# Deeper, split gather ring for the last token block's expert rows in the peer down phase, with re-paced gathers on the Pool queue

A Trainium2 kernel in raw Bass, reviewed for correctness before it was run.

## The reference

~~~python
import jax, jax.numpy as jnp
from jax import lax
import numpy as np
D_MODEL = 1024
BATCH = 1
SEQ = 512
DEPTH = 1
EPS = 1e-6
NEG_INF = -1e30
N_ATTN_HEADS = 8
ATTN_HEAD_DIM = 64
ATTN_V_DIM = 2 * ATTN_HEAD_DIM
QK_WIDTH = N_ATTN_HEADS * 2 * ATTN_HEAD_DIM
ATTN_WIDTH = N_ATTN_HEADS * ATTN_V_DIM
ROT_DIM = ATTN_HEAD_DIM // 4
ROPE_THETA = 500000.0
Q_BLOCK = 128
POOL_WINDOWS = (2, 4, 8, 16)
N_POOL_GROUPS = len(POOL_WINDOWS)
POOL_WIDTH = D_MODEL
POOL_GROUP_DIM = POOL_WIDTH // N_POOL_GROUPS
IN_WIDTH = 2 * QK_WIDTH + ATTN_WIDTH + POOL_WIDTH
N_BRANCHES = 2
N_MOD = 6
PEER_HEADS = 8
N_KEYS = 128
N_EXPERTS = N_KEYS * N_KEYS
PEER_QUERY_DIM = 256
PEER_HALF = PEER_QUERY_DIM // 2
PEER_TOPK = 16
PEER_TOKEN_BLOCK = 128
kernel_name = "hybrid_pool_diffattn_peer_block"
def rms_norm(x, gain):
    xf = x.astype(jnp.float32)
    y = xf * lax.rsqrt(jnp.mean(xf * xf, axis=-1, keepdims=True) + EPS)
    return (y * gain.astype(jnp.float32)).astype(x.dtype)
def rope_partial(t, cos, sin):
    half = ROT_DIM // 2
    c = cos[:, :, None, None, :]
    s = sin[:, :, None, None, :]
    t1 = t[..., :half].astype(jnp.float32)
    t2 = t[..., half:ROT_DIM].astype(jnp.float32)
    rot = jnp.concatenate([t1 * c - t2 * s, t2 * c + t1 * s], axis=-1).astype(t.dtype)
    return jnp.concatenate([rot, t[..., ROT_DIM:]], axis=-1)
def causal_multiscale_pool(xp):
    S = xp.shape[1]
    xf = xp.astype(jnp.float32)
    cs = jnp.cumsum(xf, axis=1)
    t = jnp.arange(S)
    outs = []
    for g, w in enumerate(POOL_WINDOWS):
        csg = cs[:, :, g]
        lag = jnp.pad(csg, ((0, 0), (w, 0), (0, 0)))[:, :S]
        cnt = jnp.minimum(t + 1, w).astype(jnp.float32)[None, :, None]
        outs.append((csg - lag) / cnt - xf[:, :, g])
    return jnp.stack(outs, axis=2).astype(xp.dtype)
def diff_attention(q, k, v, lam):
    S = q.shape[1]
    scale = ATTN_HEAD_DIM ** -0.5
    outs = []
    for i in range(S // Q_BLOCK):
        lo, hi = i * Q_BLOCK, (i + 1) * Q_BLOCK
        qb, kb, vb = q[:, lo:hi], k[:, :hi], v[:, :hi]
        s = jnp.einsum('bqhcd,bkhcd->bhcqk', qb, kb).astype(jnp.float32) * scale
        mask = (lo + jnp.arange(Q_BLOCK))[:, None] >= jnp.arange(hi)[None, :]
        p = jax.nn.softmax(jnp.where(mask, s, NEG_INF), axis=-1)
        a = p[:, :, 0] - lam * p[:, :, 1]
        outs.append(jnp.einsum('bhqk,bkhd->bqhd', a.astype(vb.dtype), vb))
    return jnp.concatenate(outs, axis=1)
def _peer_block(hb, ib, gb, down, up):
    u = down[ib]
    pre = jnp.einsum('td,thkd->thk', hb, u).astype(jnp.float32)
    w = (gb * jax.nn.gelu(pre, approximate=False)).astype(hb.dtype)
    return jnp.einsum('thk,thkd->td', w, up[ib])
def peer(h, w_query, sub_keys, down, up):
    B, S, D = h.shape
    T = B * S
    hf = h.reshape(T, D)
    q = (hf @ w_query).reshape(T, PEER_HEADS, 2, PEER_HALF)
    s = jnp.einsum('thpd,pkd->thpk', q, sub_keys).astype(jnp.float32)
    sv, si = lax.top_k(s, PEER_TOPK)
    cand = (sv[:, :, 0, :, None] + sv[:, :, 1, None, :]).reshape(T, PEER_HEADS, PEER_TOPK * PEER_TOPK)
    cand_idx = (si[:, :, 0, :, None] * N_KEYS + si[:, :, 1, None, :]).reshape(T, PEER_HEADS, PEER_TOPK * PEER_TOPK)
    top_s, top_pos = lax.top_k(cand, PEER_TOPK)
    idx = jnp.take_along_axis(cand_idx, top_pos, axis=-1)
    g = jax.nn.softmax(top_s, axis=-1)
    nb = T // PEER_TOKEN_BLOCK
    out = lax.map(
        lambda a: _peer_block(a[0], a[1], a[2], down, up),
        (hf.reshape(nb, PEER_TOKEN_BLOCK, D),
         idx.reshape(nb, PEER_TOKEN_BLOCK, PEER_HEADS, PEER_TOPK),
         g.reshape(nb, PEER_TOKEN_BLOCK, PEER_HEADS, PEER_TOPK)))
    return out.reshape(B, S, D)
def setup_inputs(seed: int = 0) -> dict:
    key = jax.random.key(seed)
    ks = jax.random.split(key, 26)
    f32 = jnp.float32
    D, L = D_MODEL, DEPTH
    def nrm(k, shape, scale):
        return jax.random.normal(k, shape, f32) * scale
    return {
        'x': nrm(ks[0], (BATCH, SEQ, D), 1.0),
        'c': nrm(ks[1], (BATCH, D), 1.0),
        'positions': jax.random.randint(ks[2], (BATCH, 1), 0, 4096, jnp.int32) + jnp.arange(SEQ, dtype=jnp.int32)[None, :],
        'norm_mix_gain': 1.0 + nrm(ks[3], (L, D), 0.05),
        'norm_ffn_gain': 1.0 + nrm(ks[4], (L, D), 0.05),
        'w_ada': nrm(ks[5], (L, D, N_MOD * D), D ** -0.5),
        'b_ada': nrm(ks[6], (L, N_MOD * D), 0.02),
        'w_in': nrm(ks[7], (L, D, IN_WIDTH), D ** -0.5),
        'w_gate': nrm(ks[8], (L, D, N_BRANCHES * D), D ** -0.5),
        'b_gate': nrm(ks[9], (L, N_BRANCHES * D), 0.02),
        'pool_w': nrm(ks[10], (L, N_POOL_GROUPS, POOL_GROUP_DIM, POOL_GROUP_DIM), POOL_GROUP_DIM ** -0.5),
        'pool_scale': 1.0 + nrm(ks[11], (L, POOL_WIDTH), 0.1),
        'lambda_q1': nrm(ks[12], (L, ATTN_HEAD_DIM), 0.1),
        'lambda_k1': nrm(ks[13], (L, ATTN_HEAD_DIM), 0.1),
        'lambda_q2': nrm(ks[14], (L, ATTN_HEAD_DIM), 0.1),
        'lambda_k2': nrm(ks[15], (L, ATTN_HEAD_DIM), 0.1),
        'attn_subln_gain': 1.0 + nrm(ks[16], (L, ATTN_WIDTH), 0.05),
        'w_branch_pool': nrm(ks[17], (L, POOL_WIDTH, D), POOL_WIDTH ** -0.5),
        'w_branch_attn': nrm(ks[18], (L, ATTN_WIDTH, D), ATTN_WIDTH ** -0.5),
        'w_out': nrm(ks[19], (L, D, D), D ** -0.5),
        'peer_w_query': nrm(ks[20], (L, D, PEER_HEADS * PEER_QUERY_DIM), D ** -0.5),
        'peer_sub_keys': nrm(ks[21], (L, 2, N_KEYS, PEER_HALF), PEER_HALF ** -0.5),
        'peer_down': nrm(ks[22], (L, N_EXPERTS, D), D ** -0.5),
        'peer_up': nrm(ks[23], (L, N_EXPERTS, D), 0.3),
        'final_norm_gain': 1.0 + nrm(ks[24], (D,), 0.05),
    }
def reference(x, c, positions, norm_mix_gain, norm_ffn_gain, w_ada, b_ada, w_in, w_gate, b_gate,
              pool_w, pool_scale, lambda_q1, lambda_k1, lambda_q2, lambda_k2, attn_subln_gain,
              w_branch_pool, w_branch_attn, w_out, peer_w_query, peer_sub_keys, peer_down, peer_up,
              final_norm_gain):
    B, S, D = x.shape
    inv_freq = ROPE_THETA ** (-jnp.arange(0, ROT_DIM, 2, dtype=jnp.float32) / ROT_DIM)
    ang = positions.astype(jnp.float32)[..., None] * inv_freq
    cos, sin = jnp.cos(ang), jnp.sin(ang)
    c_act = jax.nn.silu(c)
    for l in range(DEPTH):
        mod = (c_act @ w_ada[l] + b_ada[l]).reshape(B, N_MOD, D)
        shift_m, scale_m, gate_m, shift_f, scale_f, gate_f = [mod[:, i, None, :] for i in range(N_MOD)]
        h = rms_norm(x, norm_mix_gain[l]) * (1.0 + scale_m) + shift_m
        proj = h @ w_in[l]
        q, k, v, xp = jnp.split(proj, [QK_WIDTH, 2 * QK_WIDTH, 2 * QK_WIDTH + ATTN_WIDTH], axis=-1)
        pooled = causal_multiscale_pool(xp.reshape(B, S, N_POOL_GROUPS, POOL_GROUP_DIM))
        ya = jnp.einsum('bsgc,gcd->bsgd', pooled, pool_w[l]).reshape(B, S, POOL_WIDTH) * pool_scale[l]
        y_pool = ya @ w_branch_pool[l]
        lam_init = 0.8 - 0.6 * float(np.exp(-0.3 * l))
        lam = (jnp.exp(jnp.sum(lambda_q1[l] * lambda_k1[l]).astype(jnp.float32))
               - jnp.exp(jnp.sum(lambda_q2[l] * lambda_k2[l]).astype(jnp.float32)) + lam_init)
        qh = rope_partial(q.reshape(B, S, N_ATTN_HEADS, 2, ATTN_HEAD_DIM), cos, sin)
        kh = rope_partial(k.reshape(B, S, N_ATTN_HEADS, 2, ATTN_HEAD_DIM), cos, sin)
        vh = v.reshape(B, S, N_ATTN_HEADS, ATTN_V_DIM)
        o = diff_attention(qh, kh, vh, lam)
        o = rms_norm(o, attn_subln_gain[l].reshape(N_ATTN_HEADS, ATTN_V_DIM)) * (1.0 - lam_init)
        y_attn = o.reshape(B, S, ATTN_WIDTH) @ w_branch_attn[l]
        gates = jax.nn.sigmoid(h @ w_gate[l] + b_gate[l]).reshape(B, S, N_BRANCHES, D)
        merged = gates[:, :, 0] * y_pool + gates[:, :, 1] * y_attn
        x = x + gate_m * (merged @ w_out[l])
        h2 = rms_norm(x, norm_ffn_gain[l]) * (1.0 + scale_f) + shift_f
        x = x + gate_f * peer(h2, peer_w_query[l], peer_sub_keys[l], peer_down[l], peer_up[l])
    return rms_norm(x, final_norm_gain)
_drawn_inputs = setup_inputs
def setup_inputs(seed=0):
    import zlib
    import numpy as np
    out = dict(_drawn_inputs(seed))
    spreads = {}
    factors = {'b_gate': 8.0,
     'lambda_q1': 3.389,
     'lambda_q2': 8.0,
     'lambda_k2': 3.013,
     'attn_subln_gain': 3.405,
     'norm_ffn_gain': 3.048}
    for name, (base, spread) in spreads.items():
        noise = np.random.default_rng([zlib.crc32(name.encode()), seed]).standard_normal(out[name].shape)
        drawn = base * np.exp(spread * noise) if base else spread * noise
        out[name] = __import__('jax').numpy.asarray(drawn.astype(out[name].dtype))
    for name, factor in factors.items():
        out[name] = (out[name] * factor).astype(out[name].dtype)
    return out
~~~

## The kernel before

This version passed the check below.

Parts that the change does not touch are left out, as marked.

~~~python
import concourse.bass as bass
from concourse import mybir
from contextlib import ExitStack
import numpy as np
P = 128
D = 1024
S = 512
KT = D // P
TB = S // P
CH = 256
HEADS = 8
HD = 64
ROT = 16
WINDOWS = (2, 4, 8, 16)
PADW = 16
NKEYS = 128
PH = 8
TOPK = 16
EPS = 1e-6
LAM_INIT = 0.8 - 0.6 * float(np.exp(-0.3 * 0))
DTB = 3
DT = DTB * P
ET = 128
UN = 16
BT = 8
GC = 16
GG = 8
DN0 = 20
DNA = 16
DNB = 20
DN = DNA + DNB
DR = 3
EXP_AT = 11
ROWS = 44
NEG = -3.0e38
MASKED = -1.0e30
MAGIC = 12582912.0
TWO_PI = (6.28125, 0.0019350051879882812, 3.0199157663446332e-07)
PI_BELOW = 3.1415925
C_ID, C_ROT, C_MASK, C_FREQ, C_INV, C_IOTA = 0, 128, 256, 384, 385, 401
C_W = 401 + 128
K_C, K_BADA, K_BGATE, K_PSCALE, K_GMIX, K_GFFN, K_SUBLN = 0, 8, 56, 72, 80, 88, 96
K_W = 104
STAGES = (("xp", 4), ("gateA", 4), ("pool", 1), ("branchP", 4), ("gateB", 4), ("q", 4), ("k", 4),
          ("v", 4), ("branchA", 4), ("out", 4), ("query", 8))
def chunk_plan():
    return [(s, c) for s, n in STAGES for c in range(n)]
CHUNKS = chunk_plan()
FIRST = {s: CHUNKS.index((s, 0)) for s, _ in STAGES}
def stream_plan():
    order = [("ada", j, r) for j in range(2) for r in range(4)]
    late = [("ada", j, r) for j in range(2, 6) for r in range(4)]
    for n in range(len(CHUNKS)):
        order.append(("w", n))
        if n >= FIRST["pool"] - 3 and late:
            order.append(late.pop(0))
    return order
STREAM = stream_plan()
AT = {item: n for n, item in enumerate(STREAM)}
RAW_SLOTS = 3
def after_batch(b):
    first = DNA + b + b // 4
    return [first] + ([first + 1] if b % 4 == 3 else [])
def rows_of_batch(b):
    return list(range(2 * b, 2 * b + 2)) if b < 4 else list(range(3 * b - 4, 3 * b - 1))
def tile_plan():
    tiles = []
    for s, c in CHUNKS:
        if s == "pool":
            tiles += [(s, n, "dve") for n in range(8)]
        elif s == "v":
            tiles += [(s, c * TB + tb, "act") for tb in range(TB)]
        else:
            who = "dve" if s in ("branchP", "branchA", "out") else "act"
            tiles += [(s, 2 * c + n, who) for n in range(2)]
    tiles += [("score", n, "act") for n in range(16)]
    tiles += [("h2tok", n, "dve") for n in range(2)]
    tiles += [("x1tok", n, "act") for n in range(8)]
    tiles += [("gaterow", n, "dve") for n in range(2)]
    return tiles
TILES = tile_plan()
TILE_AT = {(k, i): n for n, (k, i, _) in enumerate(TILES)}
def emptied(kind, index):
    n = TILE_AT[kind, index]
    who = TILES[n][2]
    return who, sum(1 for t in TILES[:n + 1] if t[2] == who)
def layer(nc, consts, chans, rows, xT_d, pos_d, subk_d, ada_d, wdram, downT, down, up, gmat, ged, x1d, gated, out):
    f32, f32r = mybir.dt.float32, mybir.dt.float32r
    i32, u32 = mybir.dt.int32, mybir.dt.uint32
    ALU, ACT, AX = mybir.AluOpType, mybir.ActivationFunctionType, mybir.AxisListType
    with ExitStack() as ctx:
        def sem(name):
            return ctx.enter_context(nc.semaphore(name))
        region = ctx.enter_context(nc.sbuf_tensor("region_base", [P, 1], f32))
        base = 64
        taken = [0]
        def place(name, shape, dt, kb):
            lead = int(kb * 1024) - base
            with ExitStack() as tmp:
                if lead > 0:
                    tmp.enter_context(nc.sbuf_tensor(name + "_lead", [P, lead // 4], f32))
                t = tmp.enter_context(nc.sbuf_tensor(name, shape, dt))
            return t
        low = [0.25]
        def small(name, shape, dt=f32):
# ... lines 106 to 108 left out
            assert low[0] <= 12, low[0]
            return t
        cst = small("cst", [P, C_W])
        chan = small("chan", [P, K_W])
# ... lines 113 to 162 left out
        rms1 = place("rms1", [P, S], f32, 205)
        prob = place("prob", [P, 2, 2, S], f32, 68)
        comb = place("comb", [P, 2, S], f32, 76)
        combT = place("combT", [P, 2, S], f32, 80)
        rms_o = place("rms_o", [P, 2, S], f32, 68)
        sqo = place("sqo", [P, HEADS, S], f32, 84)
        tmpo = place("tmpo", [P, KT, S], f32, 132)
        x1T = place("x1T", [P, KT, S], f32, 132)
        h2T = place("h2T", [P, KT, S], f32, 148)
        q2T = place("q2T", [P, 2 * PH, S], f32, 68)
        s_all = place("s_all", [P, TB, 2 * PH, NKEYS], f32, 12)
        oh_eq = place("oh_eq", [P, 2, 2, BT, P], f32r, 60)
        gstage = place("gstage", [P, 2, ET, GC], f32, 44)
        ohI_hi = place("ohI_hi", [P, 2, BT, P], f32r, 76)
        ohI_lo = place("ohI_lo", [P, 2, BT, P], f32r, 84)
        s_cur = place("s_cur", [P, 2 * PH, NKEYS], f32, 132)
        s_left = place("s_left", [P, 2 * PH, NKEYS], f32, 140)
        cand_left = place("cand_left", [P, PH, TOPK * TOPK], f32, 140)
        onehot = place("onehot", [P, PH, TOPK, TOPK], f32, 140)
        dot_junk = place("dot_junk", [P, D], f32, 140)
        cand = place("cand", [P, PH, TOPK, TOPK], f32, 148)
        draw = place("draw", [P, DR, D], f32, 156)
        dhi = place("dhi", [P, DR, KT, P], f32r, 168)
        dlo = [place(f"dlo{n}", [P, KT, P], f32r, kb) for n, kb in enumerate((92, 96, 185))]
        d_ring = place("d_ring", [P, 2, D], f32, 36)
        x1stage = place("x1stage", [P, TB, D], f32, 164)
        uraw = place("uraw", [P, 4, D], f32, 20)
        uhi = place("uhi", [P, 4, D], f32r, 44)
        ulo = place("ulo", [P, 4, D], f32r, 60)
        gein = place("gein", [P, 4, DT], f32, 76)
        wf = place("wf", [P, 2, DT], f32, 82)
        w_hi = place("w_hi", [P, 4, DT], f32r, 85)
        w_lo = place("w_lo", [P, 4, DT], f32r, 91)
        gtile = place("gtile", [P, 2, DT // GC, GG * GC], f32, 100)
        zeros = place("zeros", [P, S], f32r, 124)
        gain_row = place("gain_row", [P, D], f32, 128)
        u_ring = place("u_ring", [P, 8, D], f32, 148)
        yrow = place("yrow", [P, TB, D], f32, 132)
        x1tok = place("x1tok", [P, TB, D], f32, 164)
        bias_row = place("bias_row", [P, D], f32, 132)
        at = [181.0]
        def scratch(name, shape, dt=f32):
            t = place(name, shape, dt, at[0])
            at[0] += ((int(np.prod(shape[1:])) * 4 + 63) // 64) * 64 / 1024
            assert at[0] <= 207, at
            return t
        h2row = scratch("h2row", [P, D])
        gate_row = scratch("gate_row", [P, D])
        idx3 = scratch("idx3", [P, P + UN], i32)
        assert 3 * ROWS <= P + UN
        share3 = scratch("share3", [P, P])
        picked = scratch("picked", [P, 3, P])
# ... lines 215 to 230 left out
        at = [204.5]
        pre3 = scratch("pre3", [P, 3 * ROWS])
        pre_s = scratch("pre_s", [P, ROWS])
        idxd = scratch("idxd", [P, ROWS], i32)
        gel3 = scratch("gel3", [P, P])
        wexp = scratch("wexp", [P, P])
# ... lines 237 to 241 left out
        bank = ctx.enter_context(nc.psum_tensor("bank", [P, 8, S], f32))
# ... lines 243 to 286 left out
        exp_done = sem("exp_done")
        picked_ready = sem("picked_ready")
        pickT_ready = sem("pickT_ready")
        pickTs_ready = sem("pickTs_ready")
# ... lines 291 to 294 left out
        g_stored = [sem(f"g_stored{n}") for n in range(2)]
        idx_ready = sem("idx_ready")
        draw_in = [sem(f"draw_in{n}") for n in range(DR)]
        uraw_in = [sem(f"uraw_in{n}") for n in range(4)]
        dhi_ready = sem("dhi_ready")
        dlo_ready = sem("dlo_ready")
        pre_done = sem("pre_done")
        ge_ready = sem("ge_ready")
        ge_stored = [sem(f"ge_stored{n}") for n in range(2)]
        ge_in = [sem(f"ge_in{n}") for n in range(4)]
        uhi_ready = sem("uhi_ready")
        ulo_ready = sem("ulo_ready")
        g_in = [sem(f"g_in{n}") for n in range(2)]
        g_free = sem("g_free")
        up_done = sem("up_done")
        wf_ready = sem("wf_ready")
        whi_ready = sem("whi_ready")
        wlo_ready = sem("wlo_ready")
        zeros_ready = sem("zeros_ready")
        psum_done = sem("psum_done")
        idxd_ready = sem("idxd_ready")
        idxc_ready = sem("idxc_ready")
        pool_step = sem("pool_step")
        dve_step = sem("dve_step")
        d_in = [sem(f"d_in{n}") for n in range(2)]
        u_in = [sem(f"u_in{n}") for n in range(8)]
        dot_done = sem("dot_done")
        sum_done = sem("sum_done")
        pre3_ready = sem("pre3_ready")
        gel3_ready = sem("gel3_ready")
        rows_free = sem("rows_free")
        x1b_in = sem("x1b_in")
        y_ready = sem("y_ready")
        ss_ready = sem("ss_ready")
        out_ready = sem("out_ready")
        out_stored = sem("out_stored")
        block = ctx.enter_context(nc.Block())
        def wait_emptied(eng, kind, index):
            who, n = emptied(kind, index)
            eng.wait_ge(act_emptied if who == "act" else dve_emptied, n)
        def raw_arrived(eng, n):
            eng.wait_ge(raw_in[n % RAW_SLOTS], 16 * (n // RAW_SLOTS + 1))
        def raw_w(n):
            return raw[:, AT["w", n] % RAW_SLOTS, :].rearrange("p (k n) -> p k n", k=KT)
        N_OP = dict(norm1=0, pooled=8, ya=16, o=24, merged=32, norm2=40)
        N_MEAN = dict(norm1=0, o=1, norm2=1 + HEADS)
        UNITS = [(h, qb) for h in range(HEADS) for qb in range(TB)]
        @block.sync
        def _(sp):
            sp.dma_start(cst[:, :], consts).then_inc(const_in, 16)
            sp.dma_start(chan[:, :], chans).then_inc(const_in, 16)
            sp.dma_start(xT[:, :, :], xT_d).then_inc(xT_in, 16)
            for n, item in enumerate(STREAM):
                if n >= RAW_SLOTS:
                    sp.wait_ge(raw_free, n - RAW_SLOTS + 1)
                if item[0] == "ada":
                    src = ada_d[item[1], item[2]]
                else:
                    src = wdram[CHUNKS[item[1]][0]][CHUNKS[item[1]][1]]
                sp.dma_start(raw[:, n % RAW_SLOTS, :], src).then_inc(raw_in[n % RAW_SLOTS], 16)
# ... lines 355 to 368 left out
            def load_down(i, j):
                sp.wait_ge(dlo_ready, i + 1)
                sp.dma_start(draw[:, (j + 1) % DR, :], downT[bass.ds(i, 1)].rearrange("a p n -> (a p) n"))\
                  .then_inc(draw_in[(j + 1) % DR], 16)
            for i in range(DN0):
# ... lines 374 to 381 left out
            def load_up(i, slot):
                sp.wait_ge(ulo_ready, i + 1)
                sp.dma_start(uraw[:, slot, :], up[bass.ds(i * P, P), :]).then_inc(uraw_in[slot], 16)
            for n in range(2):
                sp.wait_ge(ge_stored[n], 16 * ET // 2)
# ... lines 387 to 390 left out
            with sp.Fori(0, ET // UN) as it:
                for e in range(UN):
                    if e % GG == 0:
                        half = e // GG
                        sp.wait_ge(g_free, 2 * it + half + 1)
                        sp.dma_start(gtile[:, half],
                                     gmat[:, :, bass.ds(it * UN + e, GG), :]
                                     .rearrange("c p i t -> p c (i t)")).then_inc(g_in[half], 16)
                    sp.wait_ge(wf_ready, it * UN + e + 1)
                    sp.dma_start(gein[:, e % 4, :],
                                 ged[bass.ds(it * UN + e, 1)].rearrange("a p n -> (a p) n"))\
                      .then_inc(ge_in[e % 4], 16)
                    load_up(it * UN + e, e % 4)
# ... lines 404 to 415 left out
        def _(pe):
            def mm3(dst, lhi, llo, rhi, rlo, first, last):
                pe.matmul(dst, lhi, rhi, start=first, stop=False)
                pe.matmul(dst, lhi, rlo, start=False, stop=False)
                return pe.matmul(dst, llo, rhi, start=False, stop=last)
            def free_bank(t):
                if t >= 4:
# ... lines 423 to 452 left out
            def attention():
                def scores(u):
                    h, qb = UNITS[u]
                    par, n = u % 2, (qb + 1) * P
                    if u >= 2:
                        pe.wait_ge(prob_ready, 2 * (u - 1))
                    else:
                        wait_emptied(pe, "v", 4 * TB - 1)
                    for c in range(2):
# ... lines 462 to 465 left out
                def values(u):
                    h, qb = UNITS[u]
                    pe.wait_ge(trs_ready, u + 1)
                    if qb == 0 and h >= 2:
                        pe.wait_ge(o_ready, h - 1)
                    for kb in range(qb + 1):
                        last = pe.matmul(bank[:, 6 + h % 2, qb * P:(qb + 1) * P],
                                         v_t[:, kb, h * P:(h + 1) * P],
                                         combT[:, u % 2, kb * P:(kb + 1) * P],
                                         start=(kb == 0), stop=(kb == qb))
                    last.then_inc(pv_ready, 1)
                pe.wait_ge(rot_used, 2 * HEADS)
                scores(0)
                scores(1)
                for u, (h, qb) in enumerate(UNITS):
                    pe.wait_ge(comb_ready, u + 1)
                    if u >= 2:
                        pe.wait_ge(trs_ready, u - 1)
                    for kb in range(qb + 1):
                        last = pe.transpose(bank[:, 4 + u % 2, kb * P:(kb + 1) * P],
                                            comb[:, u % 2, kb * P:(kb + 1) * P], ident)
                    last.then_inc(tr_ready, 1)
                    if u + 2 < len(UNITS):
# ... lines 489 to 498 left out
            t = 0
            for n, (stage, c) in enumerate(CHUNKS):
                if n in ada_before:
                    ada_columns(ada_before[n])
# ... lines 503 to 527 left out
                elif stage == "v":
                    for tb in range(TB):
# ... lines 530 to 535 left out
                        t += 1
                else:
                    for m in range(2):
                        free_bank(t)
# ... lines 540 to 561 left out
            pe.wait_ge(h2_ready, 8)
            for src, tiles in ((h2T, [6, 7]), (x1T, list(range(8)))):
                for n in tiles:
                    tb, half = n // 2, n % 2
# ... lines 566 to 588 left out
            with pe.Fori(0, DTB) as tb:
                for j in range(DNA):
                    down_products(tb * DN + DN0 + j, DN0 + j)
                pe.wait_ge(picked_ready, tb + 1)
                for n in range(3):
                    last = pe.transpose(bank[:, 4, n * P:(n + 1) * P], picked[:, n, :], ident)
# ... lines 595 to 631 left out
        def _(act):
# ... lines 633 to 776 left out
            act.sem_inc(ge_ready, 2)
            def down_hi(j, tb=None):
                slot, use = (j + 1) % DR, (j + DR) // DR if (j + 1) % DR else (j + 1) // DR
                act.wait_ge(draw_in[slot], 16 * use if tb is None else tb * (16 * DN // DR) + 16 * use)
                act.activation(dhi[:, slot].rearrange("p a b -> p (a b)"), draw[:, slot, :], ACT.Copy)\
                   .then_inc(dhi_ready, 1)
            def down_tile(i, j, tb=None):
                act.wait_ge(pre_done, i + 1)
                if j >= 2:
                    act.wait_ge(ge_stored[j % 2], 16 * (j // 2) if tb is None
                                else tb * (16 * DN // 2) + 16 * (j // 2))
                act.activation(ge[:, j % 2, :], bank[:, 6 + j % 2, 0:DT], ACT.Gelu)\
# ... lines 789 to 851 left out
        def _(dve):
# ... lines 853 to 900 left out
            def inverse_root(n, dst=rms1[:, :]):
                dve.wait_ge(root_ready, n + 1)
                dve.reciprocal(dst, dst)
                dve.drain()
            def lo_part(dst, src, hi, count, scalar=None, op=ALU.add):
                dve.wait_ge(ahi_ready, count)
                if scalar is None:
                    ins = dve.tensor_tensor(dst, src, hi.bitcast(f32), ALU.subtract)
                else:
                    ins = dve.scalar_tensor_tensor(dst, src, scalar, hi.bitcast(f32), op, ALU.subtract)
                return ins.then_inc(alo_ready, 1)
            dve.memset(ones[:, :], 1.0)
            dve.memset(eps_t[:, :], EPS)
# ... lines 914 to 925 left out
            for k in range(KT):
                dve.scalar_tensor_tensor(tmp1[:, k, :], xT[:, k, :], scaleA[:, k:k + 1], rms1[:, :],
                                         ALU.mult, ALU.mult).then_inc(part_ready, 1)
            dve.sem_inc(root_used, 1)
            follow(0)
            for k in range(KT):
# ... lines 932 to 935 left out
            dve.drain()
            dve.sem_inc(pads, 1)
            dve.wait_ge(pos_in, 48)
            ang, turns = rope_w[:, 0, :], rope_w[:, 1, :]
            dve.tensor_copy(turns, pos_i[:, :])
            dve.drain()
            dve.tensor_scalar(ang, turns, cst[:, C_FREQ:C_FREQ + 1], None, ALU.mult)
            dve.drain()
            for n, shift in ((0, 0.0), (1, 0.25)):
                arg = rope_w[:, 2 + n, :]
                dve.tensor_scalar(turns, ang, 1.0 / (2 * np.pi), shift, ALU.mult, ALU.add)
                dve.drain()
                dve.tensor_scalar(turns, turns, MAGIC, None, ALU.add)
                dve.drain()
                dve.tensor_scalar(turns, turns, -MAGIC, None, ALU.add)
                dve.drain()
                dve.scalar_tensor_tensor(arg, turns, -TWO_PI[0], ang, ALU.mult, ALU.add)
# ... lines 953 to 956 left out
                if n:
                    dve.tensor_scalar(arg, arg, np.pi / 2, None, ALU.add)
                    dve.drain()
                dve.tensor_scalar(arg, arg, PI_BELOW, -PI_BELOW, ALU.min, ALU.max).then_inc(sin_arg, 1)
                dve.drain()
            for n in range(2):
# ... lines 963 to 965 left out
                dve.drain()
            dve.sem_inc(lam_arg, 1)
            dve.wait_ge(lam_exp, 1)
            dve.tensor_tensor(neglam[:, :], lamt[:, 3:4], lamt[:, 2:3], ALU.subtract)
            dve.drain()
            dve.tensor_scalar(neglam[:, :], neglam[:, :], -LAM_INIT, None, ALU.add)
            def pooling(i):
                w = WINDOWS[i // 2]
# ... lines 974 to 993 left out
            def attention():
                def maxima(u):
# ... lines 996 to 1003 left out
                    dve.drain()
                    dve.tensor_scalar(att_bias[:, par, :], att_max[:, par, :], -(HD ** -0.5), None, ALU.mult)\
                       .then_inc(max_ready, 1)
                maxima(0)
                maxima(1)
                for u, (h, qb) in enumerate(UNITS):
                    par, n = u % 2, (qb + 1) * P
                    dve.wait_ge(prob_ready, 2 * (u + 1))
# ... lines 1012 to 1017 left out
                    dve.tensor_scalar(comb[:, par, 0:n], prob[:, par, 1, 0:n], att_neg[:, par:par + 1],
                                      None, ALU.mult)
                    dve.drain()
                    dve.scalar_tensor_tensor(comb[:, par, 0:n], prob[:, par, 0, 0:n],
# ... lines 1022 to 1025 left out
                for h in range(HEADS):
# ... lines 1027 to 1030 left out
                    dve.drain()
                    dve.sem_inc(root_used, 1)
                    dve.tensor_scalar(tmpo[:, h, :], tmpo[:, h, :], 1.0 - LAM_INIT, None, ALU.mult)\
                       .then_inc(part_ready, 1)
                    dve.drain()
                    lo_part(r1_lo[:, h, :], tmpo[:, h, :], r1_hi[:, h, :], 24 + h + 1)
            for n, (stage, c) in enumerate(CHUNKS):
                if n + 1 < len(CHUNKS):
                    follow(n + 1)
# ... lines 1040 to 1044 left out
                elif stage == "pool":
                    for i in range(8):
# ... lines 1047 to 1049 left out
                        dve.drain()
                        dve.sem_inc(dve_emptied, 1)
                elif stage == "branchP":
                    for m in range(2):
# ... lines 1054 to 1058 left out
                elif stage in ("q", "k") or (stage == "v" and c == 0):
                    done = 2 * (n - FIRST["q"])
                    for r in range(max(0, done - 2), done):
                        dve.wait_ge(rot_ready, r + 1)
                        if r == 0:
                            dve.wait_ge(sin_done, 2)
                        dst = (qT if r < HEADS else kT)[:, r % HEADS, :]
                        dve.tensor_tensor(q_tmp[:, 0, :], q_raw[:, r % 2, :], rope_cos[:, :], ALU.mult)
                        dve.tensor_tensor(q_tmp[:, 1, :], bank[:, 4 + r % 2, :], rope_sin[:, :], ALU.mult)
# ... lines 1068 to 1082 left out
                elif stage == "out":
                    if c == 0:
                        dve.wait_ge(xR_in, 16)
                    for m in range(2):
# ... lines 1087 to 1097 left out
                        if i == KT - 1:
                            dve.sem_inc(x1sq_ready, 1)
                    if c == 3:
                        dve.scalar_tensor_tensor(scaleF[:, :], modc[:, 32:40], 1.0,
# ... lines 1102 to 1109 left out
                        for k in range(KT):
                            dve.tensor_scalar(h2T[:, k, :], h2T[:, k, :], modc[:, 24 + k:25 + k], None,
                                              ALU.add).then_inc(h2_ready, 1)
            for n in range(2):
# ... lines 1114 to 1139 left out
            def route(n):
# ... lines 1141 to 1150 left out
                dve.tensor_tensor(logit[:, :, :], best[:, :, :],
                                  best[:, :, 0:1].broadcast_to([P, PH, TOPK]), ALU.subtract)\
                   .then_inc(logit_ready, 1)
                dve.tensor_scalar(best_ab[:, 0], best_at[:, :, :], 4, None, ALU.logical_shift_right)
                dve.tensor_scalar(best_ab[:, 1], best_at[:, :, :], TOPK - 1, None, ALU.bitwise_and)
                dve.drain()
                dve.tensor_copy(best_f[:, :, :, :], best_ab[:, :, :, :])
# ... lines 1158 to 1161 left out
                                      ALU.is_equal)
                    dve.drain()
                    dve.tensor_tensor(onehot[:, :], onehot[:, :],
                                      top_f[:, :, x].unsqueeze(2).broadcast_to(grid), ALU.mult)
                    dve.drain()
                    dve.tensor_reduce(picked[:, x, :].rearrange("p (a b) -> p a b", a=PH), onehot[:, :],
                                      AX.X, ALU.add)
                    dve.drain()
                dve.wait_ge(exp_done, n + 1)
                dve.tensor_reduce(expsum[:, :], expo[:, :, :], AX.X, ALU.add)
                dve.drain()
                dve.reciprocal(expsum[:, :], expsum[:, :])
                dve.drain()
                return dve.tensor_tensor(picked[:, 2, :].rearrange("p (a b) -> p a b", a=PH),
                                         expo[:, :, :], expsum[:, :].unsqueeze(2)
                                         .broadcast_to([P, PH, TOPK]), ALU.mult)
            dve.wait_ge(cur_ready, 1)
            route(0)
            dve.drain()
            dve.scalar_tensor_tensor(idx3[:, 0:P], picked[:, 0, :], float(NKEYS), picked[:, 1, :],
                                     ALU.mult, ALU.add)
            dve.tensor_copy(share3[:, :], picked[:, 2, :])
            dve.drain()
            dve.sem_inc(idx_ready, 1)
            dve.sem_inc(dot_done, 2)
            with dve.Fori(0, DTB) as tb:
                dve.wait_ge(cur_ready, tb + 2)
                dve.sem_inc(dve_step, 1)
                route(tb + 1).then_inc(picked_ready, 1)
                dve.wait_ge(pickTs_ready, tb + 1)
                dve.tensor_tensor(gT_lo[:, :], bank[:, 4, 2 * P:3 * P], gT_hi[:, :].bitcast(f32),
                                  ALU.subtract)
                dve.drain()
                for b in range(P // BT):
                    par, t0 = b % 2, b * BT
                    pair = [P, 2, BT, P]
                    dve.wait_ge(gmm, tb * (P // BT) + b + 1)
                    dve.tensor_tensor(oh_eq[:, par], ijT[:, :, t0:t0 + BT].unsqueeze(3).broadcast_to(pair),
                                      iota.unsqueeze(1).unsqueeze(1).broadcast_to(pair), ALU.is_equal)
                    dve.drain()
                    for dst, g in ((ohI_hi, gT_hi), (ohI_lo, gT_lo)):
                        last = dve.tensor_tensor(dst[:, par], oh_eq[:, par, 0].bitcast(f32),
                                                 g[:, t0:t0 + BT].bitcast(f32).unsqueeze(2)
                                                 .broadcast_to([P, BT, P]), ALU.mult)
                    last.then_inc(oh_ready, 1)
                    for k in rows_of_batch(b):
                        dve.wait_ge(d_in[k % 2], tb * (8 * ROWS) + 16 * (k // 2 + 1))
                        dve.tensor_tensor_reduce(out=dot_junk[:, :], in0=d_ring[:, k % 2, :],
                                                 in1=h2row[:, :], scale=1.0, scalar=0.0, op0=ALU.mult,
                                                 op1=ALU.add, accum_out=pre_s[:, k:k + 1])\
                           .then_inc(dot_done, 1)
                        dve.drain()
                dve.tensor_copy(pre3[:, bass.ds(tb * ROWS, ROWS)], pre_s[:, :])
                dve.drain()
            dve.sem_inc(pre3_ready, 1)
            dve.sem_inc(rows_free, 1)
            dve.wait_ge(pre_done, ET)
            dve.memset(zeros[:, :].bitcast(f32), 0.0)
            dve.memset(accum[:, :], 0.0)
            dve.drain()
            for s_, n in ((zeros_ready, 1), (wf_ready, 4), (ulo_ready, 4), (g_free, 2), (sum_done, 8)):
                dve.sem_inc(s_, n)
            def up_lo(n, slot):
                dve.wait_ge(uhi_ready, n + 1)
                dve.tensor_tensor(ulo[:, slot, :], uraw[:, slot, :], uhi[:, slot, :].bitcast(f32),
                                  ALU.subtract).then_inc(ulo_ready, 1)
            up_lo(0, 0)
            dve.wait_ge(gel3_ready, 1)
            dve.tensor_tensor(wexp[:, :], gel3[:, :], share3[:, :], ALU.mult)
            dve.drain()
            with dve.Fori(0, ET // UN) as it:
                dve.tensor_copy(wexp_s[:, :], wexp[:, bass.ds(it * UN, UN)])
                dve.drain()
                for e in range(UN):
# ... lines 1236 to 1251 left out
                    if e % GG == GG - 1:
                        dve.sem_inc(g_free, 1)
            dve.drain()
            dve.wait_ge(x1b_in, 48)
            dve.wait_ge(psum_done, 1)
            for tb in (3, 0, 1, 2):
                src = accum[:, :] if tb == 3 else bank[:, 2 * tb:2 * tb + 2, :].rearrange("p a b -> p (a b)")
                dve.tensor_tensor(yrow[:, tb, :], src, gate_row[:, :], ALU.mult)
                dve.drain()
                dve.tensor_tensor(yrow[:, tb, :], yrow[:, tb, :], x1tok[:, tb, :], ALU.add)\
                   .then_inc(y_ready, 1)
            dve.wait_ge(ss_ready, 1)
            dve.reciprocal(fin_ss[:, 2, :], fin_ss[:, 1, :])
            dve.drain()
            for tb in range(TB):
                dve.scalar_tensor_tensor(yrow[:, tb, :], yrow[:, tb, :], fin_ss[:, 2, tb:tb + 1],
                                         gain_row[:, :], ALU.mult, ALU.mult).then_inc(out_ready, 1)
        @block.gpsimd
        def _(pool):
            pool.sem_inc(dlo_ready, DR)
            def down_lo(i, j):
                slot = (j + 1) % DR
                pool.wait_ge(dhi_ready, i + 1)
                pool.tensor_tensor(dlo[slot][:, :, :].rearrange("p a b -> p (a b)"), draw[:, slot, :],
                                   dhi[:, slot].rearrange("p a b -> p (a b)").bitcast(f32), ALU.subtract)\
                    .then_inc(dlo_ready, 1)
            for i in range(DN0 + DR):
                down_lo(i, i)
            with pool.Fori(0, DTB) as tb:
                for j in range(DNA):
                    down_lo(tb * DN + DN0 + DR + j, DN0 + DR + j)
                pool.wait_ge(idx_ready, 1)
                pool.wait_ge(dot_done, tb * ROWS + 2)
                pool.sem_inc(pool_step, 1)
                pool.tensor_copy(idxd[:, :], idx3[:, bass.ds(tb * ROWS, ROWS)]).then_inc(idxd_ready, 1)
                pool.wait_ge(idxd_ready, tb + 1)
                pool.sem_inc(pool_step, 1)
                for b in range(P // BT):
                    for j in after_batch(b):
                        down_lo(tb * DN + DN0 + DR + j, DN0 + DR + j)
                    for k in rows_of_batch(b):
                        pool.wait_ge(dot_done, tb * ROWS + k + 1)
                        pool.sem_inc(pool_step, 1)
                        pool.indirect_dma_start(
                            out=d_ring[:, k % 2, :], out_offset=None, in_=down,
                            in_offset=bass.IndirectOffsetOnAxis(ap=idxd[:, k:k + 1], axis=0))\
                            .then_inc(d_in[k % 2], 16)
            pool.wait_ge(rows_free, 1)
            pool.wait_ge(pre_done, ET)
            pool.wait_ge(sum_done, 8)
            pool.sem_inc(pool_step, 1)
            pool.tensor_copy(idxc[:, :], idx3[:, 0:UN]).then_inc(idxc_ready, 1)
            with pool.Fori(0, ET // UN) as it:
                pool.wait_ge(idxc_ready, it + 1)
                pool.sem_inc(pool_step, 1)
                for e in range(UN):
                    slot = e % 8
                    pool.wait_ge(sum_done, it * UN + e + 1)
                    pool.sem_inc(pool_step, 1)
                    pool.indirect_dma_start(
                        out=u_ring[:, slot, :], out_offset=None, in_=up,
                        in_offset=bass.IndirectOffsetOnAxis(ap=idxc[:, e:e + 1], axis=0))\
                        .then_inc(u_in[slot], 16)
                for slot in range(8):
                    pool.wait_ge(u_in[slot], it * (16 * UN // 8) + 16 * (UN // 8))
                pool.sem_inc(pool_step, 1)
                pool.tensor_copy(idxc[:, :], idx3[:, bass.ds((it + 1) * UN, UN)]).then_inc(idxc_ready, 1)
def constants():
    c = np.zeros((P, C_W), np.float32)
    c[:, C_ID:C_ID + P] = np.eye(P)
    inv = (500000.0 ** (-np.arange(0, ROT, 2) / ROT)).astype(np.float32)
    for p in range(P):
# ... lines 1324 to 1328 left out
        if r < ROT:
            c[p, C_FREQ] = inv[r % (ROT // 2)]
    c[:, C_MASK:C_MASK + P] = np.where(np.arange(P)[:, None] >= np.arange(P)[None, :], 0.0, MASKED)
    c[:, C_INV:C_INV + 16] = 1.0 / np.arange(1, 17)
    c[:, C_IOTA:C_IOTA + P] = np.arange(P)
    return c
def kernel(**inputs):
    import concourse.bacc as bacc
    from concourse.bass_utils import run_bass_kernel_spmd
    a = {k: np.asarray(v) for k, v in inputs.items()}
    def chunks(w):
        n = w.shape[1]
        return np.ascontiguousarray(w.reshape(KT, P, n // CH, CH).transpose(2, 1, 0, 3).reshape(n // CH, P, KT * CH))
    def columns(v):
        return v.reshape(-1, P).T
    w_in, w_gate = a["w_in"][0], a["w_gate"][0]
    arrays = {
        "consts": constants(),
        "chans": np.ascontiguousarray(np.concatenate(
            [columns(a[k].reshape(-1)) for k in ("c", "b_ada", "b_gate", "pool_scale", "norm_mix_gain",
                                                 "norm_ffn_gain", "attn_subln_gain")], axis=1)),
        "rows": np.ascontiguousarray(np.broadcast_to(np.concatenate(
            [a["final_norm_gain"], a["b_ada"][0, 5 * D:], a["lambda_q1"][0], a["lambda_k1"][0],
             a["lambda_q2"][0], a["lambda_k2"][0]])[None, :], (P, 2 * D + 4 * HD))),
        "xT": np.ascontiguousarray(a["x"][0].T.reshape(KT, P, S).transpose(1, 0, 2)),
        "pos": np.ascontiguousarray(np.broadcast_to(a["positions"], (P, S))),
# ... lines 1355 to 1364 left out
        "downT": np.ascontiguousarray(a["peer_down"][0].reshape(ET, P, KT, P).transpose(0, 3, 2, 1)
                                      .reshape(ET, P, D)),
        "down": np.ascontiguousarray(a["peer_down"][0]), "up": np.ascontiguousarray(a["peer_up"][0]),
    }
    nc = bacc.Bacc("TRN2", target_bir_lowering=False, num_devices=1)
    t = {k: nc.dram_tensor("in_" + k, v.shape, mybir.dt.from_np(v.dtype), kind="ExternalInput").ap()
         for k, v in arrays.items()}
    gmat = nc.dram_tensor("gmat", (DT // GC, P, ET, GC), mybir.dt.float32, kind="Internal").ap()
    ged = nc.dram_tensor("ged", (ET, P, DT), mybir.dt.float32, kind="Internal").ap()
    gated = nc.dram_tensor("gated", (P, D), mybir.dt.float32, kind="Internal").ap()
    x1d = nc.dram_tensor("x1d", (P, TB, D), mybir.dt.float32, kind="Internal").ap()
    out = nc.dram_tensor("out", (TB, P, D), mybir.dt.float32, kind="ExternalOutput").ap()
    wdram = {s: t["w_" + s] for s, _ in STAGES}
    layer(nc, t["consts"], t["chans"], t["rows"], t["xT"], t["pos"], t["subk"], t["ada"], wdram,
          t["downT"], t["down"], t["up"], gmat, ged, x1d, gated, out)
    r = run_bass_kernel_spmd(nc, [{"in_" + k: v for k, v in arrays.items()}], core_ids=[0])
    return r.results[0]["out"].reshape(1, S, D)
~~~

## The change

The down phase fetches expert rows for the fourth token block by indirect DMA and dots each with `h2row` on the Vector engine. The change deepens the landing ring from two rows to five by adding three 4 KiB slots in the area that routing uses only at the start of each trip. Pool issues five gathers as soon as routing is finished, then refills each slot as its dot completes and does this ahead of the `down_lo` work. Rows per trip become 45, spread as three for each of fifteen batches, so that the ring divides evenly into every trip.

~~~diff
--- before.py
+++ after.py
@@ -30,9 +30,10 @@
 DNB = 20
 DN = DNA + DNB
 DR = 3
 EXP_AT = 11
-ROWS = 44
+DROWS = 5
+ROWS = 45
 NEG = -3.0e38
 MASKED = -1.0e30
 MAGIC = 12582912.0
 TWO_PI = (6.28125, 0.0019350051879882812, 3.0199157663446332e-07)
@@ -61,9 +62,9 @@
 def after_batch(b):
     first = DNA + b + b // 4
     return [first] + ([first + 1] if b % 4 == 3 else [])
 def rows_of_batch(b):
-    return list(range(2 * b, 2 * b + 2)) if b < 4 else list(range(3 * b - 4, 3 * b - 1))
+    return list(range(3 * b - 3, 3 * b)) if b else []
 def tile_plan():
     tiles = []
     for s, c in CHUNKS:
         if s == "pool":
@@ -183,9 +184,9 @@
         cand = place("cand", [P, PH, TOPK, TOPK], f32, 148)
         draw = place("draw", [P, DR, D], f32, 156)
         dhi = place("dhi", [P, DR, KT, P], f32r, 168)
         dlo = [place(f"dlo{n}", [P, KT, P], f32r, kb) for n, kb in enumerate((92, 96, 185))]
-        d_ring = place("d_ring", [P, 2, D], f32, 36)
+        d_ring = [place(f"d_ring{n}", [P, D], f32, kb) for n, kb in enumerate((36, 40, 144, 148, 152))]
         x1stage = place("x1stage", [P, TB, D], f32, 164)
         uraw = place("uraw", [P, 4, D], f32, 20)
         uhi = place("uhi", [P, 4, D], f32r, 44)
         ulo = place("ulo", [P, 4, D], f32r, 60)
@@ -315,9 +316,9 @@
         idxd_ready = sem("idxd_ready")
         idxc_ready = sem("idxc_ready")
         pool_step = sem("pool_step")
         dve_step = sem("dve_step")
-        d_in = [sem(f"d_in{n}") for n in range(2)]
+        d_in = [sem(f"d_in{n}") for n in range(DROWS)]
         u_in = [sem(f"u_in{n}") for n in range(8)]
         dot_done = sem("dot_done")
         sum_done = sem("sum_done")
         pre3_ready = sem("pre3_ready")
@@ -1182,9 +1183,9 @@
                                      ALU.mult, ALU.add)
             dve.tensor_copy(share3[:, :], picked[:, 2, :])
             dve.drain()
             dve.sem_inc(idx_ready, 1)
-            dve.sem_inc(dot_done, 2)
+            dve.sem_inc(dot_done, DROWS)
             with dve.Fori(0, DTB) as tb:
                 dve.wait_ge(cur_ready, tb + 2)
                 dve.sem_inc(dve_step, 1)
                 route(tb + 1).then_inc(picked_ready, 1)
@@ -1204,10 +1205,10 @@
                                                  g[:, t0:t0 + BT].bitcast(f32).unsqueeze(2)
                                                  .broadcast_to([P, BT, P]), ALU.mult)
                     last.then_inc(oh_ready, 1)
                     for k in rows_of_batch(b):
-                        dve.wait_ge(d_in[k % 2], tb * (8 * ROWS) + 16 * (k // 2 + 1))
-                        dve.tensor_tensor_reduce(out=dot_junk[:, :], in0=d_ring[:, k % 2, :],
+                        dve.wait_ge(d_in[k % DROWS], tb * (16 * ROWS // DROWS) + 16 * (k // DROWS + 1))
+                        dve.tensor_tensor_reduce(out=dot_junk[:, :], in0=d_ring[k % DROWS][:, :],
                                                  in1=h2row[:, :], scale=1.0, scalar=0.0, op0=ALU.mult,
                                                  op1=ALU.add, accum_out=pre_s[:, k:k + 1])\
                            .then_inc(dot_done, 1)
                         dve.drain()
@@ -1280,23 +1281,29 @@
             with pool.Fori(0, DTB) as tb:
                 for j in range(DNA):
                     down_lo(tb * DN + DN0 + DR + j, DN0 + DR + j)
                 pool.wait_ge(idx_ready, 1)
-                pool.wait_ge(dot_done, tb * ROWS + 2)
+                pool.wait_ge(dot_done, tb * ROWS + DROWS)
                 pool.sem_inc(pool_step, 1)
                 pool.tensor_copy(idxd[:, :], idx3[:, bass.ds(tb * ROWS, ROWS)]).then_inc(idxd_ready, 1)
                 pool.wait_ge(idxd_ready, tb + 1)
                 pool.sem_inc(pool_step, 1)
+                pool.wait_ge(picked_ready, tb + 1)
+                def gather(k):
+                    pool.wait_ge(dot_done, tb * ROWS + k + 1)
+                    pool.sem_inc(pool_step, 1)
+                    pool.indirect_dma_start(
+                        out=d_ring[k % DROWS][:, :], out_offset=None, in_=down,
+                        in_offset=bass.IndirectOffsetOnAxis(ap=idxd[:, k:k + 1], axis=0))\
+                        .then_inc(d_in[k % DROWS], 16)
+                for k in range(DROWS):
+                    gather(k)
                 for b in range(P // BT):
+                    for k in rows_of_batch(b):
+                        if k + DROWS < ROWS:
+                            gather(k + DROWS)
                     for j in after_batch(b):
                         down_lo(tb * DN + DN0 + DR + j, DN0 + DR + j)
-                    for k in rows_of_batch(b):
-                        pool.wait_ge(dot_done, tb * ROWS + k + 1)
-                        pool.sem_inc(pool_step, 1)
-                        pool.indirect_dma_start(
-                            out=d_ring[:, k % 2, :], out_offset=None, in_=down,
-                            in_offset=bass.IndirectOffsetOnAxis(ap=idxd[:, k:k + 1], axis=0))\
-                            .then_inc(d_in[k % 2], 16)
             pool.wait_ge(rows_free, 1)
             pool.wait_ge(pre_done, ET)
             pool.wait_ge(sum_done, 8)
             pool.sem_inc(pool_step, 1)
~~~

## The check

The check is the build for the chip, then a run in the instruction-level simulator with its race detector on. The run must end, and the outputs must be finite and agree with the reference within bounds. The ways it can end:

A. it passes
B. a data race: two accesses to the same memory (SBUF, PSUM or DRAM) that nothing orders, a PSUM bank conflict among them
C. a semaphore race: a wait that different increments can meet, or an increment or clear that is not ordered with a wait and can change what the wait sees
D. deadlock or hang: instructions wait on each other for ever, whether the build finds the cycle, the simulator stops, or the run times out
E. NaN or inf turns up in an output or on the way
F. wrong values: finite, but they differ from the reference by more than the check allows
G. a read of memory that was never written or still holds another tile's data, or an access out of bounds
H. the build refuses the kernel: no space, an operand or instruction that the hardware rules do not allow, or a check of the builder such as low-precision accumulation
I. the chip stops the program with an error

## The review, before the run

**New ring addresses (highest risk).** Slots are 4 KiB at 36, 40, 144, 148 and 152 KiB.
- The first two cover the same bytes as the old ring.
- The other three overlap the upper half of `s_left`, `cand_left` and `onehot` (140–148) and all of `cand` (148–156).
- They miss `dot_junk` (140–144), `s_cur` (132–140) and `draw` (from 156).

`route` writes this area in every trip, so nothing live across trips can sit there. Pool now has `pool.wait_ge(picked_ready, tb + 1)` before its first gather. `picked_ready` is raised by the last instruction of `route(tb + 1)`, which follows drained reads of `onehot`. The older `x1T` and `h2T` readers had to precede route's writes already, so they are ordered transitively.

In the other direction, the next route follows 45 dots on the same engine. Each dot waited for its row to land and is drained.

**Slot reuse.** `dot_done` starts with 5. After row k−5 of trip tb its value is 5 + 45·tb + (k−4) = 45·tb + k + 1. That is exactly what `gather(k)` waits for. The first five gathers of a later trip follow `pool.wait_ge(dot_done, tb * ROWS + DROWS)`, which means all earlier dots are done. That wait also protects `idxd` from being overwritten under a DMA that still reads it.

**Arrival counts.** Each slot takes 45/5 = 9 rows per trip, so 144 increments, matching `16 * ROWS // DROWS`. The wait inside a trip is 16·(k//5+1). Each slot has its own semaphore and at most one DMA in flight, so partial completions cannot mix. The old step was `8 * ROWS`, which suits two slots; it was replaced.

**Row coverage.** Batch 0 has no rows. Batches 1–15 give 3b−3..3b−1, which is 0..44 once each. Pool issues 0–4, then k+5 while that is below 45, so 5..44 once each. Batch 14 issues only 44 and batch 15 none.

**Deadlock.** Pool now waits for the dots of batch b before `down_lo` for `after_batch(b)`, later than before.
- Dots of batch b need rows up to 3b−1. The last of these is issued at k = 3b−6, in Pool's batch b−1 and ahead of that batch's `down_lo`.
- They also need `gmm`. With two `oh_eq` buffers that should mean PE finished batch b−2. PE then needs only lo parts that Pool made batches earlier, since `down_lo` runs DR = 3 tiles ahead.
- The `picked_ready` wait comes after the `DNA` loop. Route's exponential at `EXP_AT = 11` falls inside the first 16 tiles, so Pool has already supplied what ACT needs.

No cycle appears.

**Bounds and space.**
- 3·45 = 135 fits `idx3` (144), and the assert still holds.
- Columns 128–143 were already read by the last `idxc` copy, so they are written. Columns 128–131 were already used as gather indices; 132–134 should be the same padding.
- `pre3` rounds to 576 bytes before and after (528 and 540). `pre_s` and `idxd` stay at 192. The scratch layout does not move.
- `pre_s` has all 45 columns written before its copy.
- Three extra semaphores should be within the 256 on the core, of which some are reserved.

**Later phases.** `u_ring` (148–180) overlaps two of the slots. Its gathers wait for `rows_free` and `sum_done`, both raised after the last dot. Five gathers in flight is fewer than the eight the up phase already runs.

**Numerics.** Each dot has the same operands and order as before. Extra padding rows land in `pre3` columns beyond 128, while `gel3` and `wexp` hold only 128.

**Least trust.** The three slots at 144–156. Their safety rests on the single `picked_ready` wait and on no omitted buffer being live there between route and the end of the trip. `dot_junk` is the only such buffer visible, and it ends at 144.

Chances: A 0.90, B 0.03, C 0.01, D 0.03, E 0.005, F 0.01, G 0.01, H 0.004, I 0.001.

Forecast: A.

## The result

The version passed the check.

## An earlier try

An earlier version of this change failed with a data race:

~~~text
RaceCondition: Single-core race (core 0)
WRITE(dot_junk) without proper synchronization with prior op WRITE(dot_junk) which is DVE instruction #874, but this WRITE is only synchronized with DVE instructions through #871.
Prior Instruction I-9812 : DVE TENSOR_TENSOR_REDUCE wait:S[d_in0]>=R[DVE_tmp_9809] out=[dt.float32@dot_junk_set:[[1024, 128], [1, 1024]], dt.float32@pre_s_set:[[45, 128], [1, 1]]] in=[dt.float32@d_ring0_set:[[1024, 128], [1, 1024]], dt.float32@h2row_set:[[1024, 128], [1, 1024]], 0, 1] isa_opcode=174 verify=True op_name=TENSOR_TENSOR_REDUCE rd1_en=True subdim=0 shape=CustomDveShape.TTSS imm2=0.0 row=1 perf_max=0 stateful=False 
Current Instruction I-9814 : DVE TENSOR_TENSOR_REDUCE wait:S[d_in1]>=R[DVE_tmp_9809] out=[dt.float32@dot_junk_set:[[1024, 128], [1, 1024]], dt.float32@pre_s_set+1:[[45, 128], [1, 1]]] in=[dt.float32@d_ring1_set:[[1024, 128], [1, 1024]], dt.float32@h2row_set:[[1024, 128], [1, 1024]], 0, 1] isa_opcode=174 verify=True op_name=TENSOR_TENSOR_REDUCE rd1_en=True subdim=0 shape=CustomDveShape.TTSS imm2=0.0 row=1 perf_max=0 stateful=False 
~~~

From that version to this one:

~~~diff
--- before.py
+++ after.py
@@ -1205,19 +1205,19 @@
                                                  g[:, t0:t0 + BT].bitcast(f32).unsqueeze(2)
                                                  .broadcast_to([P, BT, P]), ALU.mult)
                     last.then_inc(oh_ready, 1)
                     for k in rows_of_batch(b):
                         dve.wait_ge(d_in[k % DROWS], tb * (16 * ROWS // DROWS) + 16 * (k // DROWS + 1))
                         dve.tensor_tensor_reduce(out=dot_junk[:, :], in0=d_ring[k % DROWS][:, :],
                                                  in1=h2row[:, :], scale=1.0, scalar=0.0, op0=ALU.mult,
                                                  op1=ALU.add, accum_out=pre_s[:, k:k + 1])\
                            .then_inc(dot_done, 1)
-                    dve.drain()
+                        dve.drain()
                 dve.tensor_copy(pre3[:, bass.ds(tb * ROWS, ROWS)], pre_s[:, :])
                 dve.drain()
             dve.sem_inc(pre3_ready, 1)
             dve.sem_inc(rows_free, 1)
             dve.wait_ge(pre_done, ET)
             dve.memset(zeros[:, :].bitcast(f32), 0.0)
             dve.memset(accum[:, :], 0.0)
             dve.drain()
             for s_, n in ((zeros_ready, 1), (wf_ready, 4), (ulo_ready, 4), (g_free, 2), (sum_done, 8)):
~~~

## Which parts matter

Each of these was run through the same check:

- the change without its part at lines 187 to 319 (from `d_ring = place("d_ring", [P, 2, D], f32, 36)`) of the kernel before: was refused by the build ("AssertionError: custom_op TENSOR_TENSOR_REDUCE: partition size mismatch: AP[0] has 128 partitions, AP[1] has 2 partitions /   line 1385, in kernel: layer(nc, t["consts"], t["chans"], t["rows"], t["xT"], t["pos"], t["subk"], t["ada"], wdram, /   line 852, in layer: @block.vector")
- the change without its part at lines 1186 to 1186 (from `dve.sem_inc(dot_done, 2)`) of the kernel before: deadlocked ("DeadlockException: Deadlock detected! / simulate(): machine quiescent with 9 timeline(s) still parked — deadlock: /   core 0 I-10446: parked on SemWait { wait: SyncWait { sync_type: semaphore, id: 202, ant_name: Some("dot_done"), wait_mode: sem_ge_reg, wait_value: None, wait_reg: Some("Pool_tmp_10443") }, receive_overhead_ns: 8 }")

## Why

**Dot output and the drain.** An earlier try decides this place. It had the same ring and the same counts, but `dve.drain()` stood once per batch, after the row loop. The race detector stopped it on two `TENSOR_TENSOR_REDUCE` writes of `dot_junk`. Their operands (`d_ring0`/`pre_s` column 0 and `d_ring1`/`pre_s` column 1) identify rows 0 and 1, which `rows_of_batch` puts together in batch 1.

Within a batch, each dot writes a different `pre_s` column and reads a different slot, but all write `out=dot_junk[:, :]`. The wait on `d_in[k % DROWS]` orders a dot after its DMA, and `.then_inc(dot_done, 1)` is waited on by Pool. Neither orders one dot against the previous one. With `dve.drain()` inside `for k in rows_of_batch(b)`, where the kernel before already had it, each write is complete before the next. That `dot_junk` is never used as a result in the code shown did not matter to the detector. The Trainium skill's page "VectorE: DVE Perf Modes" likewise says that program order on that engine does not by itself make an earlier write visible to the next instruction.

**Credit for free slots.** `dve.sem_inc(dot_done, DROWS)` supplies five credits. Pool's entry wait is `pool.wait_ge(dot_done, tb * ROWS + DROWS)`.

With the line left at 2, the run deadlocked with an instruction parked on `dot_done` through a Pool register. By count, the first trip's entry wait needs 5 and finds 2. In Pool's order that wait stands before the first `gather(k)`. In the Vector engine's order, the first dot stands after a wait on `d_in[0]`, which only a gather can raise. So Pool waits for dots, and the dots cannot start without Pool.

With five credits, `gather(k)` for k ≥ 5 needs 45·tb + k + 1, which is reached exactly when row k−5 is done. That is the row that held the same slot.

**Arrival counts.** Each slot receives 9 rows per trip, so 144 increments. The wait's step `16 * ROWS // DROWS` is also 144. Had `ROWS` stayed 44, four slots would take 9 rows and one 8, and the step would round to 140. The counts would then disagree across trips (not run).

**Overlap with routing.** Slots 2 to 4 at 144, 148 and 152 KiB lie over `s_left`, `cand_left`, `onehot` and `cand`. `pool.wait_ge(picked_ready, tb + 1)` holds the first gather until the last instruction of `route(tb + 1)`, after the drained `onehot` work. In the first trip, `idx_ready` and the five credits are already given before `route(1)`. Without this wait, the DMAs could therefore land while routing uses the area (not run). The next route is ordered after the dots by their drains on the same engine.

**Order on Pool.** Rows of batch b are issued at the latest in Pool's batch b−1, before that batch's `down_lo`. Pool's wait for dots is therefore always for rows already sent. The run ended, so the left-out PE and ACT code closes no cycle with it.

**The ring declaration.** Leaving out the part at lines 187 to 319 leaves two `d_in` semaphores and makes `d_ring[k % DROWS]` index the partition axis of the old tensor; the build stops at the latter and refuses 128 partitions against 2. This shows that the parts belong together and says nothing about the addresses.

**Not settled.** No run drops the `picked_ready` wait, moves a slot, or restores `down_lo` ahead of the gathers. What the change gains in time is not shown either.

## On a chip

The pass leaves open how five indirect gathers in flight, plus dots with two SBUF inputs beside Pool work, behave in time on a chip; the Trainium skill's page "SBUF — State Buffer" describes blocking there. The code gives each slot its own semaphore with one DMA outstanding, and the up phase already uses eight slots, but no chip run is shown.

## The review in hindsight

The forecast was right. The deciding steps were the `dot_done` count, "exactly what `gather(k)` waits for", and the reading of `picked_ready` as the guard for slots 144–156. The run with two credits confirms that the seed is load-bearing.

There is one real gap. The review says each dot "is drained" only to order the dots against the next route. It never names `dot_junk` as the buffer that all dots write, and mentions it for where it lies and when it is live. The earlier try shows that the drain's place inside the row loop was a point where this change could break, and that version did; the version reviewed keeps the drain where the kernel before had it. The lines to see it were printed: `out=dot_junk[:, :]` in every dot, with no wait by the Vector engine on its own `dot_done`.

"With two `oh_eq` buffers that should mean PE finished batch b−2" was an inference about left-out code. The pass supports the conclusion that there is no cycle but does not verify that count.

## What to carry to other kernels

When a ring is deepened, recompute the starting credits, the entry wait, the per-slot arrivals per trip and the wait step together; here credits left at 2 against an entry wait for 5 stopped the program. Check the scratch outputs as well as the ring: a throwaway buffer written by back-to-back Vector engine instructions still needs a drain or a wait between the writes to pass the race detector, as the earlier try showed. Different input slots and different result columns do not help if one output is shared.
